# A change to a kernel

A Trainium2 kernel in Tile for eight cores. Each change is traced through the code before it is run; then its result is given, and at the end why.

## The inputs

From the reference program:

~~~python
D_MODEL = 2048
BATCH = 1
SEQ = 256
DEPTH = 2
CHUNK = 64
QB = 128
HEAD_DIM = 64
A_HEADS = 16
A_KV_HEADS = 4
WINDOW = 128
WINDOW_CHUNKS = WINDOW // CHUNK
B_HEADS = 16
KV_RANK = 256
IDX_HEADS = 8
IDX_DIM = 64
TOPK_MAX = 256
C_HEADS = 16
C_HEAD_DIM = 128
NUM_BUCKETS = 32
MAX_DISTANCE = 128
D_FF = 5632
CONV_W = 3
EPS = 1e-6
N_EVEN = (DEPTH + 1) // 2
N_ODD = DEPTH // 2
EVEN_SPLITS = (A_HEADS * HEAD_DIM, A_KV_HEADS * HEAD_DIM, A_KV_HEADS * HEAD_DIM,
               B_HEADS * HEAD_DIM, KV_RANK, IDX_HEADS * IDX_DIM, IDX_DIM, IDX_HEADS)
EVEN_IN = sum(EVEN_SPLITS)
MIX_WIDTH_EVEN = (A_HEADS + B_HEADS) * HEAD_DIM
MIX_WIDTH_ODD = C_HEADS * C_HEAD_DIM
kernel_name = 'hybrid_chunk_causal_swa_dsa_stickbreak_convffn'
_drawn_inputs = setup_float32
def setup_float32(seed: int = 0) -> dict:
    key = jax.random.key(0)
    ks = jax.random.split(key, 21)
    D = D_MODEL
    def nrm(k, shape, scale):
        return jax.random.normal(k, shape, jnp.float32) * scale
    return {
        'x': nrm(ks[0], (BATCH, SEQ, D), 1.0),
        'c': nrm(ks[1], (BATCH, D), 1.0),
        'rel_bias': nrm(ks[2], (NUM_BUCKETS, A_HEADS + B_HEADS), 0.5),
        'ada_w': nrm(ks[3], (DEPTH, D, 6 * D), D ** -0.5),
        'ada_b': nrm(ks[4], (DEPTH, 6 * D), 0.02),
        'norm_mix_g': 1.0 + nrm(ks[5], (DEPTH, D), 0.02),
        'norm_ffn_g': 1.0 + nrm(ks[6], (DEPTH, D), 0.02),
        'ev_w_in': nrm(ks[7], (N_EVEN, D, EVEN_IN), D ** -0.5),
        'ev_kv_norm_g': 1.0 + nrm(ks[8], (N_EVEN, KV_RANK), 0.02),
        'ev_w_uk': nrm(ks[9], (N_EVEN, B_HEADS, HEAD_DIM, KV_RANK), KV_RANK ** -0.5),
        'ev_w_uv': nrm(ks[10], (N_EVEN, B_HEADS, KV_RANK, HEAD_DIM), KV_RANK ** -0.5),
        'ev_sinks': nrm(ks[11], (N_EVEN, A_HEADS), 0.5),
        'ev_w_out': nrm(ks[12], (N_EVEN, MIX_WIDTH_EVEN, D), MIX_WIDTH_EVEN ** -0.5),
        'od_w_in': nrm(ks[13], (N_ODD, D, 3 * MIX_WIDTH_ODD), D ** -0.5),
        'od_w_out': nrm(ks[14], (N_ODD, MIX_WIDTH_ODD, D), MIX_WIDTH_ODD ** -0.5),
        'ffn_w_up': nrm(ks[15], (DEPTH, D, 2 * D_FF), D ** -0.5),
        'ffn_conv_w': nrm(ks[16], (DEPTH, CONV_W, 2 * D_FF), CONV_W ** -0.5),
        'ffn_conv_b': nrm(ks[17], (DEPTH, 2 * D_FF), 0.02),
        'ffn_w_down': nrm(ks[18], (DEPTH, D_FF, D), D_FF ** -0.5),
        'final_g': 1.0 + nrm(ks[19], (D,), 0.02),
    }
def setup_float32(seed=0):
    import zlib
    import numpy as np
    out = dict(_drawn_inputs(seed))
    spreads = {}
    factors = {'norm_mix_g': 3.079,
     'norm_ffn_g': 3.011,
     'ev_kv_norm_g': 8.0,
     'ev_sinks': 64.0,
     'ffn_conv_b': 3.607,
     'final_g': 8.296}
    for name, (base, spread) in spreads.items():
        noise = np.random.default_rng([zlib.crc32(name.encode()), seed]).standard_normal(out[name].shape)
        drawn = base * np.exp(spread * noise) if base else spread * noise
        out[name] = __import__('jax').numpy.asarray(drawn.astype(out[name].dtype))
    for name, factor in factors.items():
        out[name] = (out[name] * factor).astype(out[name].dtype)
    return out
def setup_inputs():
    return {k: jnp.asarray(v).astype(jnp.bfloat16) for k, v in setup_float32(0).items()}
~~~

## The kernel

This version passes the check below. Parts that the changes do not touch are left out, as marked.

~~~python
import numpy as np
import ml_dtypes
from concourse import mybir, masks
import concourse.bass as bass
BF, F32, F16 = mybir.dt.bfloat16, mybir.dt.float32, mybir.dt.float16
AF = mybir.ActivationFunctionType
OP = mybir.AluOpType
AX = mybir.AxisListType
ET = mybir.EngineType
EPS = 1e-6
OFF = (0, 128, 320, 448, 576, 256)
NEG = -1e30
_RUNS = [(15, 165),
         (14, 27), (13, 18), (12, 14), (11, 9), (10, 7), (9, 4), (8, 4), (7, 1), (6, 1), (5, 1), (4, 1), (3, 1), (2, 1), (1, 1), (0, 1), (17, 1), (18, 1), (19, 1), (20, 1), (21, 1), (22, 1), (23, 1), (24, 4), (25, 4), (26, 7), (27, 9), (28, 14), (29, 18), (30, 27), (31, 38)]
_BUCKETS = [b for b, n in _RUNS for _ in range(n)]
def input_shard_spec():
    a = ("core_a", "core_b", "hbm")
    return {
        "x": (None, None, a),
        "norm_mix_g": (None, a), "norm_ffn_g": (None, a), "final_g": (a,),
        "ev_w_uk": (None, a, None, None), "ev_w_uv": (None, a, None, None), "ev_sinks": (None, a),
        "ev_w_out": (None, None, a), "od_w_out": (None, None, a),
        "ffn_w_down": (None, a, None),
    }
def _tables():
# ... lines 26 to 31 left out
    ones = np.ones((128, 128))
    tab = np.concatenate([ident, anti, nlow, strict, dmask, ones, -ones], axis=1)
    onehot = np.zeros((32, 384))
    onehot[np.array(_BUCKETS), np.arange(384)] = 1.0
    ch = np.arange(256) // 64
    valid = np.where(ch[None, :] <= ch[:, None], 0.0, NEG).astype(np.float32)
    sel = np.tile(np.eye(32), (4, 1))
    pick = np.zeros((4, 2, 16, 2, 2, 8))
    for h in range(4):
        for b in range(2):
            for g in range(2):
                pick[h, b, :, g, b, 4 * g + h] = 8.0 ** -1.5
    spread = np.zeros((128, 128))
    spread[:16] = np.tile(np.eye(16), (1, 8))
    sel = np.ascontiguousarray(np.concatenate([sel, pick.reshape(128, 32), spread], axis=1)).astype(np.float32)
    bf = lambda a: np.ascontiguousarray(a).astype(ml_dtypes.bfloat16)
    return bf(tab), bf(onehot), np.ascontiguousarray(valid), sel
def kernel(tc, ins, outs):
    nc = tc.nc
    V, S, T, G, SP = nc.vector, nc.scalar, nc.tensor, nc.gpsimd, nc.sync
    out = outs[0]
# ... lines 53 to 56 left out
    with ExitStack() as es:
        P = es.enter_context(tc.sbuf_pool(name="p", bufs=1))
        W = es.enter_context(tc.sbuf_pool(name="w", bufs=1))
        A = es.enter_context(tc.sbuf_pool(name="a", bufs=2))
        PS = es.enter_context(tc.psum_pool(name="ps", bufs=1))
        def pt(shape, dt, name):
            return P.tile(shape, dt, name=name)
        def at(shape, dt, name, bufs=2):
            size = (4 if dt == F32 else 2) * int(np.prod(shape[1:]))
            for lim, n in ((512, 8), (1024, 8), (2048, 5)):
                if size <= lim and size > lim // 8:
                    t = A.tile([128, lim // 4], F32, name=name, tag=f"t{lim}", bufs=n)[0:shape[0]]
                    if dt != F32:
                        t = t.bitcast(dt)
                    t = t[:, 0:int(np.prod(shape[1:]))]
                    if len(shape) == 3:
                        t = t.rearrange("p (a b) -> p a b", a=shape[1])
                    return t
            return A.tile(shape, dt, name=name, tag=name, bufs=bufs)
        def ps(dt=F32, tag="mm", bufs=4, n=None):
            n = n or (512 if dt == F32 else 1024)
            return PS.tile([128, n], dt, name="ps_" + tag, tag=tag, bufs=bufs)
        def pss():
            return ps(tag="st", bufs=2)
        def psa(dt=F32):
            return ps(dt=dt, tag="at", bufs=2)
        es.enter_context(tc.manual_schedule(engines={ET.PE, ET.SP, ET.Pool}))
        S.preload_act_table_set("natural_log_exp_and_others")
# ... lines 85 to 87 left out
        def one(dst, src):
            d = SP.dma_start(out=dst, in_=src)
            if len(recent) >= ahead[0]:
                tc.add_manual_dep(d.ins, recent[-ahead[0]].ins.name,
                                  mybir.DependencyInfo(mybir.DependencyClass.Sync, mybir.DependencyReason.DATA),
                                  reason="limit the loads in flight")
            recent.append(d)
            if small and len(recent) > 7:
                small.pop(0)()
        def wdma(dst, src, parts=2):
            parts = parts * split[0] if parts == 2 else parts
            n = dst.shape[1] // parts
            for i in range(parts):
                one(dst[:, n * i:n * i + n], src[:, n * i:n * i + n])
        def w4(shape, name, tag="w4"):
            return W.tile(shape, BF, name=name, tag=tag, bufs={"w4": 8, "ada": 4, "dn": 5}[tag])
        def wu(i, name):
            return W.tile([128, 8, (320, 384)[i]], BF, name=name, tag=f"wu{i}", bufs=4)
        busy = pt([128, 512], BF, "busy")
        V.memset(busy[:], 1.0)
        def warm(n):
            p = ps()
            for _ in range(n):
                T.matmul(p[:], busy[:, 0:128], busy[:], start=True, stop=True)
        pid = SP.partition_id()
        xin = pt([128, 2, 256], BF, "xin")
        S.dma_start(out=xin[:], in_=ins["x"][0].rearrange("(t p) f -> p t f", p=128))
        tab = pt([128, 7, 128], BF, "tab")
        S.dma_start(out=tab[:, 0], in_=tab_d[:, 0:128])
        c16 = pt([16, 128], BF, "c16")
        S.dma_start(out=c16[:], in_=ins["c"][0].rearrange("(k p) -> k p", p=128))
        ident, anti, nlow, strict, dmask, ones, nones = [tab[:, i] for i in range(7)]
        rows = pt([18, 256], BF, "rows")
        def later(dst, src):
            def go():
                with nc.allow_non_contiguous_dma(reason="small columns"):
                    SP.dma_start(out=dst, in_=src)
            small.append(go)
        S.dma_start(out=rows[12:14], in_=ins["norm_mix_g"][:, :])
        S.dma_start(out=rows[14:16], in_=ins["norm_ffn_g"][:, :])
        S.dma_start(out=rows[16:17], in_=ins["final_g"].rearrange("(o f) -> o f", o=1))
        S.dma_start(out=rows[17:18], in_=ins["ev_kv_norm_g"][:, :])
# ... lines 130 to 132 left out
        sel, pick, spread = selt[:, 0:32], selt[:, 32:64].rearrange("p (g c) -> p g c", g=2), selt[0:16, 64:192]
# ... lines 134 to 154 left out
        def load_ada(l, j):
            ts = []
            for i in range(2):
                t = w4([128, 8, 256], f"ada{l}{j}{i}", "ada")
                wdma(t[:], ada_v[:, l, 8 * i:8 * i + 8, j, bass.ds(pid * 256, 256)])
                ts.append(t)
            return ts
# ... lines 162 to 166 left out
        w_ix = pt([128, 2, 584], BF, "w_ix")
# ... lines 168 to 174 left out
        w_qa = w4([128, 16, 128], "w_qa")
        w_qb = w4([128, 16, 128], "w_qb")
# ... lines 177 to 181 left out
        def load_out(name, src):
            v = src.rearrange("(k p) f -> p k f", p=128)
            ts = []
            for i in range(2):
                t = w4([128, 8, 256], f"{name}{i}")
                wdma(t[:], v[:, 8 * i:8 * i + 8])
                ts.append(t)
            return ts
        up_v = ins["ffn_w_up"].rearrange("l (k p) (g f) -> p l k g f", p=128, g=2)
        def load_up(l, ps_=(0, 1)):
            ts = {}
            for i in ps_:
                c0, cn_ = ((0, 320), (320, 384))[i]
                for g in range(2):
                    for kc in range(2):
                        n = f"up{l}{i}{g}{kc}"
                        t = wu(i, n)
                        wdma(t[:], up_v[:, l, 8 * kc:8 * kc + 8, g, bass.ds(pid * 704 + c0, cn_)], parts=4)
                        ts[i, g, kc] = t
            return ts
        def up_w(up, g, k, c0, n):
            i = 0 if c0 < 320 else 1
            c0 -= 320 * i
            return up[i, g, k // 8][:, k % 8, c0:c0 + n]
        dn5 = pt([128, 2048], BF, "dn5")
        V.memset(dn5[64:128], 0.0)
        def load_down(l):
            ts = [None] * 6
            for k in (0, 1, 2, 3, 5, 4):
                n = 128 if k < 5 else 64
                t = w4([128, 2048], f"dn{l}{k}", "dn") if k < 5 else dn5
                wdma(t[0:n], ins["ffn_w_down"][l, OFF[k]:OFF[k] + n])
                ts[k] = t
            return ts
# ... lines 216 to 236 left out
        V.memset(epst[:], EPS)
        def stt(out_, in0, scalar, in1, op0, op1):
            V.scalar_tensor_tensor(out=out_, in0=in0, scalar=scalar, in1=in1, op0=op0, op1=op1)
        HM = pt([128, 8, 2, 256], F16, "HM")
        HL = pt([128, 8, 2, 256], BF, "HL")
        HF = pt([128, 8, 2, 256], F16, "HF")
        FR = HL[:].rearrange("p a b f -> p (a b f)").rearrange("p (h c R f) -> p h c R f", h=2, c=2, R=8)
        FIN = HM[:].rearrange("p a b f -> p (a b f)").bitcast(BF).rearrange("p (h c R f) -> p h c R f", h=2, c=2, R=8)
        SSQ = pt([8, 4, 128], F32, "SSQ")
        WIP = pt([16, 8, 2, 8], F32, "WIP")
        MK = pt([128, 2, 256], BF, "MK")
        FS = pt([128, 2, 8, 1], F32, "FS")
        OB = pt([128, 2, 8, 2, 128], F16, "OB")
        OBv = [OB[:, h] for h in range(2)]
        QIP = OB[0:64].rearrange("p a b c d -> p (a b c d)").bitcast(F32).rearrange("p (R h b q) -> p R h b q", R=8, h=8, b=2)
        KIP = HL[0:64].rearrange("p a b f -> p (a b f)").bitcast(F32).rearrange("p (R k) -> p R k", R=8)
        groups = [list(range(8))]
        shared = [HM[:], HL[:], HF[:], OB[:], SSQ[:], WIP[:], MK[:], FS[:]]
        cc = es.enter_context(tc.collective(replica_groups=groups, shared_outs=shared, sems=44))
        used = [0]
        def bcast(dst, src, **kw):
            sem = cc.sems[used[0]]
            used[0] += 1
            cc.remote_dma_broadcast_einops(dst, src, remote_sem=sem, **kw)
            cc.wait_inc(sem, 16, acquire=[dst])
        x = pt([128, 2, 256], F32, "x")
        pst = ps(dt=BF)
        for ft in range(2):
            for t in range(2):
                T.transpose(pst[:, ft * 256 + t * 128: ft * 256 + t * 128 + 128], xin[:, t, ft * 128:ft * 128 + 128], ident)
        V.tensor_copy(x[:].rearrange("p a b -> p (a b)"), pst[:, 0:512])
        def norm_sq(hb, full=False):
            n = 256 if full else 128
            sl = slice(128 * hb, 128 * hb + n)
            sq = at([128, 2, n], F32 if full else BF, "sq")
            for ft in range(2):
                V.tensor_tensor(out=sq[:, ft], in0=x[:, ft, sl], in1=x[:, ft, sl], op=OP.mult)
            return sq
        def norm_ssq(sq, slot, full=False):
            n = 256 if full else 128
            p = pss()
            for ft in range(2):
                T.matmul(p[0:1, 0:n], ones1[:] if full else onesb[:], sq[:, ft], start=(ft == 0), stop=(ft == 1))
            r = at([1, n], F32, "ssqrow")
            if slot == 1:
                S.activation(r, p[0:1, 0:n], AF.Copy)
            else:
                V.tensor_copy(r, p[0:1, 0:n])
            dst = SSQ[:, slot:slot + n // 128].rearrange("p a b -> p (a b)")
            bcast(dst, r, repeat="R p f -> S (R p) f")
            return dst
        def rstd_bc(src, n):
            p = pss()
            T.matmul(p[:, 0:n], ones8[:], src, start=True, stop=True)
            rs = at([128, n], F32, "rs")
            S.activation(rs, p[:, 0:n], AF.Ln, bias=epst[:], scale=1.0 / 2048)
            S.activation(rs, rs, AF.Exp, scale=-0.5)
            return rs
        src = norm_ssq(norm_sq(0, True), 0, True)
        cols = pt([128, 2, 18], F32, "cols")
        cf = pt([16, 128], F32, "cf")
        t1 = pt([16, 128], F32, "t1")
        V.tensor_copy(cf[:], c16[:])
        V.tensor_scalar(out=t1[:], in0=cf[:], scalar1=-80.0, scalar2=None, op0=OP.max)
# ... lines 301 to 303 left out
        V.tensor_tensor(out=cf[:], in0=cf[:], in1=t1[:], op=OP.mult)
# ... lines 305 to 308 left out
        V.tensor_tensor(out=cact[:, :, 1], in0=pc[:, 0:16], in1=cact[:, :, 0], op=OP.subtract)
        mods = pt([128, 12, 2], F32, "mods")
        gsc = pt([128, 4, 2], F32, "gsc")
        def mod(l, j):
            mod_ev(l, j, mod_mm(l, j))
        def mod_mm(l, j):
            ts = ada_t[l, j]
            pm = pss()
            n = 2 if l == 0 and j < 2 else 1
            for ft in range(2):
                for k in range(16):
                    T.matmul(pm[:, n * ft:n * ft + n], ts[k // 8][:, k % 8, ft * 128:ft * 128 + 128], cact[:, k, 0:n],
                             start=(k == 0), stop=(k == 15))
            return pm
        def mod_ev(l, j, pm):
            n = 2 if l == 0 and j < 2 else 1
            m = mods[:, l * 6 + j]
            if n == 2:
                V.tensor_reduce(out=m, in_=pm[:, 0:4].rearrange("p (a b) -> p a b", b=2), axis=AX.X, op=OP.add)
                V.tensor_tensor(out=m, in0=m, in1=cols[:, :, l * 6 + j], op=OP.add)
            else:
                V.tensor_tensor(out=m, in0=pm[:, 0:2], in1=cols[:, :, l * 6 + j], op=OP.add)
            if j in (1, 4):
                n = (12 if j == 1 else 14) + l
                stt(gsc[:, 2 * l + j // 4], m, 1.0, cols[:, :, n], OP.add, OP.mult)
        def M(l, j, ft):
            return mods[:, l * 6 + j, ft:ft + 1]
        def norm_h(src, l, which, hb, dst, mid_=None):
            sl = slice(128 * hb, 128 * hb + 128)
            rs = rstd_bc(src, 128)
            hf = at([128, 2, 128], F32, "hf")
            hi = at([128, 2, 128], F16, "hi")
            for ft in range(2):
                stt(hf[:, ft], x[:, ft, sl], gsc[:, 2 * l + which, ft:ft + 1], rs, OP.mult, OP.mult)
            if mid_:
                mid_()
            S.activation(hi[:, 0], hf[:, 0], AF.Identity, bias=M(l, 3 * which, 0))
            V.tensor_scalar(out=hi[:, 1], in0=hf[:, 1], scalar1=M(l, 3 * which, 1), scalar2=None, op0=OP.add)
            bcast(dst[:, :, :, sl], hi, repeat="R p t f -> S p R t f")
        warm(4)
        pst = ps(dt=BF)
        for ft in range(2):
            T.transpose(pst[:, ft * 32:ft * 32 + 18], rows[:, ft * 128:ft * 128 + 128], ident[0:18, 0:18])
        V.tensor_copy(cols[:], pst[:, 0:64].rearrange("p (a b) -> p a b", a=2)[:, :, 0:18])
        mod(0, 1)
        warm(1)
        rs0 = rstd_bc(src, 256)
        mod(0, 0)
        warm(6)
        hf0 = at([128, 2, 256], F32, "hf0")
        hi0 = at([128, 2, 256], F16, "hi0")
        lo0 = at([128, 2, 256], F16, "lo0")
        for ft in range(2):
            stt(hf0[:, ft], x[:, ft], gsc[:, 0, ft:ft + 1], rs0, OP.mult, OP.mult)
            S.activation(hi0[:, ft], hf0[:, ft], AF.Identity, bias=M(0, 0, ft))
            stt(lo0[:, ft], hf0[:, ft], M(0, 0, ft), hi0[:, ft], OP.add, OP.subtract)
        bcast(HM[:], hi0, repeat="R p t f -> S p R t f")
        qipv = HF[0:64].rearrange("p a b f -> p (a b f)").bitcast(F32).rearrange("p (b h q) -> p b h q", b=2, h=8)
        qip = [qipv[:, b] for b in range(2)]
        for pr2 in range(2):
            p = ps()
            for i in range(2):
                for n in range(4):
                    c = 128 * (2 * pr2 + i)
                    T.matmul(p[:, 256 * i:256 * i + 256], w_ix[:, n // 2, c:c + 128], (hi0, lo0)[n % 2][:, n // 2],
                             start=(n == 0), stop=(n == 3))
            for b in range(2):
                pv = p[:].rearrange("p (i b q) -> p i b q", i=2, b=2)[:, :, b]
                dv = qip[b][:, 4 * pr2:4 * pr2 + 4].rearrange("p (i o) q -> p i o q", o=2)
                S.activation(dv[:, :, 0], pv[0:64], AF.Copy)
                V.tensor_copy(dv[:, :, 1], pv[64:128])
        p = ps()
        for n in range(4):
            T.matmul(p[0:64, 0:256], w_ix[:, n // 2, 512:576], (hi0, lo0)[n % 2][:, n // 2], start=(n == 0), stop=(n == 3))
        for b in range(2):
            for n in range(4):
                T.matmul(p[:, 256 + 8 * b:264 + 8 * b], (hi0, lo0)[n % 2][:, n // 2, 128 * b:128 * b + 128], w_ix[:, n // 2, 576:584],
                         start=(n == 0), stop=(n == 3))
        kip = at([64, 256], F32, "kip")
        V.tensor_copy(kip, p[0:64, 0:256])
        wip = at([128, 2, 8], F32, "wip")
        V.tensor_copy(wip[:].rearrange("p a b -> p (a b)"), p[:, 256:272])
        for b in range(2):
            bcast(QIP[:, :, :, b], qip[b], rearrange="R d h (S q) -> S d R h q")
        bcast(KIP, kip, repeat="R d k -> S d R k")
        bcast(WIP[:], wip[:], rearrange="R (S q) b h -> S q R b h")
        def conv_cols(l, j, g):
            if j < 5:
                return [cw[:, j, l * 6 + t * 2 + g:l * 6 + t * 2 + g + 1] for t in range(3)] + \
                       [cw[:, j, 12 + 2 * l + g:13 + 2 * l + g]]
            return [cw[:, 6, l * 3 + t:l * 3 + t + 1] for t in range(3)] + [cw[:, 6, 6 + l:7 + l]]
        KA = [pt([128, 256], F16, f"KA{h}") for h in range(2)]
        KB = [pt([128, 256], F16, f"KB{h}") for h in range(2)]
        for h in range(2):
            V.memset(KA[h][64 * (1 - h):64 * (1 - h) + 64], 0.0)
            V.memset(KB[h][64 * (1 - h):64 * (1 - h) + 64], 0.0)
        VA = pt([128, 2, 192], F16, "VA")
        VB = pt([128, 2, 192], F16, "VB")
        V.memset(VA[:], 0.0)
        V.memset(VB[:], 0.0)
        cn = pt([128, 2, 256], F16, "cn")
        qa = pt([128, 256], F16, "qa")
        qb = pt([128, 256], F16, "qb")
        kvgc = cols[:, :, 17]
        ALL = slice(0, 256)
        st = {}
        def hk(H, k, sl):
            return H[:, k // 2, k % 2, sl]
        def l0_scores():
            QIs = at([64, 256], F32, "QIs")
            V.tensor_reduce(out=QIs, in_=QIP.rearrange("p R h b q -> p (h b q) R"), axis=AX.X, op=OP.add)
            pk = pss()
            for R in range(8):
                T.matmul(pk[0:64, 0:96], identf[0:64, 0:64], KIP[:, R, 0:96], start=(R == 0), stop=(R == 7))
            KIs = at([64, 256], F32, "KIs")
            S.activation(KIs[:, 0:96], pk[0:64, 0:96], AF.Copy)
            V.tensor_reduce(out=KIs[:, 96:256], in_=KIP[:, :, 96:256].rearrange("p R k -> p k R"), axis=AX.X, op=OP.add)
            w16 = at([16, 16], F32, "w16")
            V.tensor_reduce(out=w16[:], in_=WIP[:].rearrange("p R b h -> p (b h) R"), axis=AX.X, op=OP.add)
            pw = pss()
            T.matmul(pw[:, 0:16], spread, w16[:], start=True, stop=True)
            we = at([128, 2, 16], F32, "we")
            warm(2)
            for g in range(2):
                V.tensor_tensor(out=we[:, g], in0=pw[:, 0:16], in1=pick[:, g], op=OP.mult)
            wv = at([128, 2], F32, "wv")
            V.tensor_reduce(out=wv[:], in_=we[:], axis=AX.X, op=OP.add)
            p = psa()
            for g in range(2):
                T.matmul(p[:, 256 * g:256 * g + 256], QIs[:, 128 * g:128 * g + 128], KIs, start=True, stop=True)
            r = at([128, 2, 256], F32, "ridx")
            for g in range(2):
                V.tensor_scalar(out=r[:, g], in0=p[:, 256 * g:256 * g + 256], scalar1=0.0, scalar2=wv[:, g:g + 1], op0=OP.max, op1=OP.mult)
            st["r"] = r
        def l0_topk():
            r = st["r"]
            p2 = psa()
            for g in range(2):
                T.matmul(p2[0:32, 0:256], sel, r[:, g], start=(g == 0), stop=(g == 1))
            sc = at([32, 256], F32, "sc")
            V.tensor_tensor(out=sc, in0=p2[0:32, 0:256], in1=valid[:], op=OP.add)
            for i in range(8):
                m8 = at([32, 8], F32, "m8")
                V.max(out=m8[:], in_=sc)
                V.match_replace(out=sc, in_to_replace=m8[:], in_values=sc, imm_value=-3e38)
            V.tensor_scalar(out=sc, in0=sc, scalar1=-2e38, scalar2=NEG, op0=OP.is_gt, op1=OP.mult)
            mb = at([32, 256], BF, "mb")
            V.tensor_tensor(out=mb, in0=sc, in1=valid[:], op=OP.add)
            bcast(MK[:, 0, 0:128], mb[0:16, 0:128], repeat="R p f -> S (R p) f")
            bcast(MK[:, 1], mb[16:32], repeat="R p f -> S (R p) f")
        def l0_proj_c(lo, hi):
            if lo == 0:
                st["pcl"] = ps()
            pcl = st["pcl"]
            for n in range(lo, hi):
                rt, k = n // 16, n % 16
                T.matmul(pcl[:, 256 * rt:256 * rt + 256], w_cl[k // 8][:, k % 8, 128 * rt:128 * rt + 128], hk(HM, k, ALL),
                         start=(k == 0), stop=(k == 15))
            if hi == 32:
                craw = at([128, 2, 256], F32, "craw")
                csq = at([128, 2, 256], BF, "csq")
                S.activation(craw.rearrange("p a b -> p (a b)"), pcl[:], AF.Copy)
                S.activation(csq, craw, AF.Square)
                st["craw"], st["csq"] = craw, csq
        def l0_norm_c():
            p = pss()
            for rt in range(2):
                T.matmul(p[:, 0:256], ones, st["csq"][:, rt], start=(rt == 0), stop=(rt == 1))
            rs = at([128, 256], F32, "crs")
            S.activation(rs, p[:, 0:256], AF.Ln, bias=epst[:], scale=1.0 / 256)
            S.activation(rs, rs, AF.Exp, scale=-0.5)
            st["crs"] = rs
        def l0_cn():
            for rt in range(2):
                stt(cn[:, rt], st["craw"][:, rt], kvgc[:, rt:rt + 1], st["crs"], OP.mult, OP.mult)
        def l0_q(w, dst):
            pq = ps()
            for k in range(16):
                T.matmul(pq[:, 0:256], w[:, k], hk(HM, k, ALL), start=(k == 0), stop=(k == 15))
            S.activation(dst[:], pq[:, 0:256], AF.Copy, scale=0.125)
        def l0_kv():
            pq = ps()
            for k in range(16):
                T.matmul(pq[:, 0:256], w_kv[:, k], hk(HM, k, ALL), start=(k == 0), stop=(k == 15))
            kv = at([128, 256], F16, "kvt")
            S.activation(kv, pq[:, 0:256], AF.Copy)
            S.activation(KA[0][0:64, :], pq[0:64, 0:256], AF.Copy)
            S.activation(KA[1][64:128, :], pq[0:64, 0:256], AF.Copy)
            st["kv"] = kv
        def l0_va():
            pv = ps(F16)
            for b in range(2):
                T.transpose(pv[:, 128 * b:128 * b + 128], st["kv"][:, 128 * b:128 * b + 128], identh[:])
            S.activation(VA[:, :, 64:128], pv[:, 0:256].rearrange("p (b f) -> p b f", b=2)[:, :, 64:128], AF.Copy)
        def l0_kvb():
            pk = ps()
            for rt in range(2):
                T.matmul(pk[:, 0:256], ukT[:, rt], cn[:, rt], start=(rt == 0), stop=(rt == 1))
            for b in range(2):
                for rt in range(2):
                    T.matmul(pk[:, 256 + 128 * b:384 + 128 * b], cn[:, rt, 128 * b:128 * b + 128], uv[:, rt].rearrange("p h d -> p (h d)"),
                             start=(rt == 0), stop=(rt == 1))
            S.activation(KB[0][0:64, :], pk[0:64, 0:256], AF.Copy)
            V.tensor_copy(KB[1][64:128, :], pk[64:128, 0:256])
            for h in range(2):
                S.activation(VB[:, :, 128 * h:128 * h + 64],
                             pk[:, 256:512].rearrange("p (b f) -> p b f", b=2)[:, :, 64 * h:64 * h + 64], AF.Copy)
        opay = [None, None]
        class Attend:
            def __init__(self, hb, q, K, bt, dsa, Vp, vcols, slot):
                self.__dict__.update(hb=hb, q=q, K=K, bt=bt, dsa=dsa, Vp=Vp, vcols=vcols, slot=slot, nk=128 * (hb + 1))
            def scores(self):
                hb, nk = self.hb, self.nk
                sco = ps() if self.dsa else psa()
                self.sv = sco[:, 0:2 * nk].rearrange("p (h k) -> p h k", h=2)
                for h in range(2):
                    o = self.sv[:, h]
                    T.matmul(o, self.q[:, 128 * hb:128 * hb + 128], self.K[h][:, 0:nk], start=True, stop=False)
                    T.matmul(o, anti, BT[:, self.bt + h, 256 - nk:256], start=False, stop=not self.dsa)
                    if self.dsa:
                        T.matmul(o, ident, MK[:, hb, 0:nk], start=False, stop=True)
            def rowmax(self):
                self.nm = at([128, 2], F32, "nm", 4)
                V.tensor_reduce(out=self.nm[:], in_=self.sv, axis=AX.X, op=OP.max, negate=True)
                if not self.dsa:
                    V.tensor_tensor(out=self.nm[:], in0=self.nm[:], in1=nsink[:], op=OP.min)
            def exp(self):
                self.pr = at([128, 2, 256], F16, "pr")
                self.den = at([128, 2], F32, "den", 4)
                for h in range(2):
                    S.activation(self.pr[:, h, 0:self.nk], self.sv[:, h], AF.Exp, bias=self.nm[:, h:h + 1], accum_out=self.den[:, h:h + 1])
                if not self.dsa:
                    self.es = at([128, 2], F32, "es")
                    for h in range(2):
                        S.activation(self.es[:, h:h + 1], sinkf[:, h:h + 1], AF.Exp, bias=self.nm[:, h:h + 1])
            def scale(self):
                if not self.dsa:
                    V.tensor_tensor(out=self.den[:], in0=self.den[:], in1=self.es[:], op=OP.add)
                V.reciprocal(out=self.den[:], in_=self.den[:])
                for h in range(2):
                    pr = self.pr[:, h, 0:self.nk]
                    V.tensor_scalar(out=pr, in0=pr, scalar1=self.den[:, h:h + 1], scalar2=None, op0=OP.mult)
            def trans(self, dve=False):
                nkt = self.hb + 1
                ptp = psa(F16)
                for h in range(2):
                    for kt in range(nkt):
                        c = (h * nkt + kt) * 128
                        T.transpose(ptp[:, c:c + 128], self.pr[:, h, 128 * kt:128 * kt + 128], identh[:])
                self.pT = at([128, 4, 128], F16, "pT")
                dst = self.pT[:, 0:2 * nkt].rearrange("p a b -> p (a b)")
                if dve:
                    V.tensor_copy(dst, ptp[:, 0:2 * self.nk])
                else:
                    S.activation(dst, ptp[:, 0:2 * self.nk], AF.Copy)
            def out(self):
                hb, nkt = self.hb, self.hb + 1
                po = pss()
                n = 0
                for h in range(2):
                    for kt in range(nkt):
                        T.matmul(po[:, 0:128], self.Vp[:, kt, self.vcols[h]:self.vcols[h] + 128], self.pT[:, h * nkt + kt],
                                 start=(n == 0), stop=(n == 2 * nkt - 1))
                        n += 1
                if self.slot == 0:
                    opay[hb] = at([128, 2, 128], F16, "opay")
                V.tensor_copy(opay[hb][:, self.slot], po[:, 0:128])
                if self.slot == 1:
                    bcast(OBv[hb], opay[hb], repeat="R p t f -> S p R t f")
        def mix_out(l, hb, w, mid_=None):
            sl = slice(128 * hb, 128 * hb + 128)
            p = ps()
            for ft in range(2):
                for k in range(16):
                    R, t = (k % 8, k // 8) if l == 0 else (k // 2, k % 2)
                    T.matmul(p[:, 128 * ft:128 * ft + 128], w[k // 8][:, k % 8, 128 * ft:128 * ft + 128], OBv[hb][:, R, t],
                             start=(k == 0), stop=(k == 15))
            if mid_:
                mid_()
            for ft in range(2):
                stt(x[:, ft, sl], p[:, 128 * ft:128 * ft + 128], M(l, 2, ft), x[:, ft, sl], OP.mult, OP.add)
        mid = [pt([128, 6, 128], F16, f"mid{h}") for h in range(2)]
        for h in range(2):
# ... lines 592 to 594 left out
        def pu():
            turn[0] += 1
            return psa() if turn[0] % 3 == 2 else ps()
        def ffn_up(l, hb, up, js, hook=None, flush=False):
            lo = 0 if hb == 0 else 126
            n = 128 if hb == 0 else 130
            off = n - 128
            def tap(p, acc, c, d, dst=None):
                dst = acc if dst is None else dst
                if hb == 0:
                    stt(dst[:, d:128], p[:, 0:128 - d], c, acc[:, d:128], OP.mult, OP.add)
                    if dst is not acc:
                        V.tensor_copy(dst[:, 0:d], acc[:, 0:d])
                else:
                    stt(dst, p[:, 2 - d:130 - d], c, acc, OP.mult, OP.add)
            def first(p, acc, cs):
                S.activation(acc, p[:, off:off + 128], AF.Identity, scale=cs[2], bias=cs[3])
            def clamp(g, np_):
                t = at([128, 128], F16, "gt")
                V.tensor_scalar(out=t[0:np_], in0=g, scalar1=-80.0, scalar2=None, op0=OP.max)
                return t[0:np_]
            def later_gate(dst, t, g, v):
                e = at([128, 128], F32, "acce")[0:t.shape[0]]
                pend_e.append(lambda: S.activation(e, t, AF.Exp, scale=-1.0))
                pend_e.append(lambda: S.activation(e, e, AF.Ln, bias=1.0))
                pend_e.append(lambda: S.activation(t, e, AF.Exp, scale=-1.0))
                pend_m.append(lambda: V.tensor_tensor(out=v, in0=g, in1=v, op=OP.mult))
                pend_m.append(lambda: V.tensor_tensor(out=dst, in0=t, in1=v, op=OP.mult))
            def step(q, n=1):
                for _ in range(min(n, len(q))):
                    q.pop(0)()
# ... lines 626 to 689 left out
        def ffn_sum(l, hb, c):
            sl = slice(128 * hb, 128 * hb + 128)
            p = pss()
            for R in range(8):
                T.matmul(p[:, 0:128], FR[:, hb, c, R], ident, start=(R == 0), stop=(R == 7))
            stt(x[:, c, sl], p[:, 0:128], M(l, 5, c), x[:, c, sl], OP.mult, OP.add)
        KT = pt([128, 2, 256], F16, "KT")
        VC = pt([128, 2, 256], F16, "VC")
        QT = [None, None]
        def l1_q(hb, wq, hook=None):
            sl = slice(128 * hb, 128 * hb + 128)
            QT[hb] = at([128, 2, 128], F16, "QT")
            pq = ps()
            for h in range(2):
                for k in range(16):
                    T.matmul(pq[:, 128 * h:128 * h + 128], wq[k // 8][:, k % 8, 128 * h:128 * h + 128], hk(HM, k, sl),
                             start=(k == 0), stop=(k == 15))
                if hook and h == 0:
                    hook()
            S.activation(QT[hb].rearrange("p a b -> p (a b)"), pq[:, 0:256], AF.Copy, scale=128.0 ** -0.5)
        def l1_k(hb, wk):
            sl = slice(128 * hb, 128 * hb + 128)
            pk = ps()
            for h in range(2):
                for k in range(16):
                    T.matmul(pk[:, 128 * h:128 * h + 128], wk[k // 8][:, k % 8, 128 * h:128 * h + 128], hk(HM, k, sl),
                             start=(k == 0), stop=(k == 15))
            V.tensor_copy(KT[:, :, sl], pk[:, 0:256].rearrange("p (a b) -> p a b", a=2))
        def l1_v(hb, wv, hook=None):
            sl = slice(128 * hb, 128 * hb + 128)
            pv = ps()
            for k in range(16):
                T.matmul(pv[:, 0:256], hk(HM, k, sl), wv[k // 8][:, k % 8], start=(k == 0), stop=(k == 15))
                if hook and k == 10:
                    hook()
            V.tensor_copy(VC[:, hb], pv[:, 0:256])
# ... lines 726 to 772 left out
        def final_pre(hb):
            sl = slice(128 * hb, 128 * hb + 128)
            sq = at([128, 2, 128], BF, "sq")
            S.activation(sq[:], x[:, :, sl], AF.Square)
            xg = at([128, 2, 128], BF, "xg2")
            for c in range(2):
                V.tensor_scalar(out=xg[:, c], in0=x[:, c, sl], scalar1=cols[:, c, 16:17], scalar2=None, op0=OP.mult)
            return sq, xg
# ... lines 781 to 794 left out
        def final_send(hb, c):
            sl = slice(128 * hb, 128 * hb + 128)
            xg = at([128, 128], BF, "xg")
            pf = psa(BF)
            V.tensor_scalar(out=xg, in0=x[:, c, sl], scalar1=cols[:, c, 16:17], scalar2=None, op0=OP.mult)
            T.transpose(pf[:, 0:128], xg, ident)
            xt = at([128, 128], BF, "xt")
            S.activation(xt, pf[:, 0:128], AF.Copy)
            bcast(FIN[:, hb, c], xt, repeat="R p f -> S p R f")
        def final_end():
            sl = slice(128, 256)
            xg = at([128, 128], BF, "xg")
            V.tensor_scalar(out=xg, in0=x[:, 1, sl], scalar1=cols[:, 1, 16:17], scalar2=None, op0=OP.mult)
            sq = at([128, 2, 128], BF, "sq")
            S.activation(sq[:], x[:, :, sl], AF.Square)
            p = pss()
            pf = psa(BF)
            T.transpose(pf[:, 0:128], xg, ident)
            for ft in range(2):
                T.matmul(p[:, 0:1], sq[:, ft], ones[:, 0:1], start=(ft == 0), stop=(ft == 1))
            xt = at([128, 128], BF, "xt")
            r = at([128, 1], F32, "fssq")
            S.activation(xt, pf[:, 0:128], AF.Copy)
            V.tensor_copy(r[:], p[:, 0:1])
            bcast(FS[:, 1], r[:], repeat="R p o -> S p R o")
            bcast(FIN[:, 1, 1], xt, repeat="R p f -> S p R f")
        def final_out(hb):
            s = at([128, 1], F32, "fs")
            V.tensor_reduce(out=s[:], in_=FS[:, hb].rearrange("p r o -> p (r o)"), axis=AX.X, op=OP.add)
            S.activation(s[:], s[:], AF.Ln, bias=epst[:], scale=1.0 / 2048)
            S.activation(s[:], s[:], AF.Exp, scale=-0.5)
            o = w4([128, 2048], f"o{hb}")
            ov = o[:].rearrange("p (R c f) -> p c R f", R=8, c=2)
            V.tensor_scalar(out=ov[:, 0], in0=FIN[:, hb, 0], scalar1=s[:], scalar2=None, op0=OP.mult)
            V.tensor_scalar(out=ov[:, 1, 0:5], in0=FIN[:, hb, 1, 0:5], scalar1=s[:], scalar2=None, op0=OP.mult)
            S.activation(ov[:, 1, 5:8], FIN[:, hb, 1, 5:8], AF.Copy, scale=s[:])
            SP.dma_start(out=out[0, 128 * hb:128 * hb + 128, :], in_=o[:])
        es.enter_context(tc.manual_schedule(engines={ET.Activation, ET.DVE}))
        A0, A1 = [Attend(hb, qa, KA, 0, False, VA, (64, 0), 0) for hb in range(2)]
        B0, B1 = [Attend(hb, qb, KB, 2, True, VB, (0, 64), 1) for hb in range(2)]
        pst = ps()
        T.matmul(pst[0:4, 0:384], rb[:], oneh[:], start=True, stop=True)
        ubf = pt([4, 384], BF, "ubf")
        S.activation(ubf[:], pst[0:4, 0:384], AF.Copy)
        u_d = tc.dram_tile([4, 384], BF, name="u_d")
        G.dma_start(out=u_d[:], in_=ubf[:])
        BT = pt([128, 4, 256], BF, "BT")
        ud = u_d[:]
        G.dma_start(out=BT[:], in_=bass.AP(ud.tensor, ud.offset, [[1, 128], [384, 4], [1, 256]]))
        warm(6)
        l0_proj_c(0, 32)
        warm(3)
        l0_scores()
        warm(3)
        l0_topk()
        sinkf = pt([128, 2], F32, "sinkf")
        nsink = pt([128, 2], F32, "nsink")
        S.activation(sinkf[:], sinks[:], AF.Copy)
        S.activation(nsink[:], sinks[:], AF.Copy, scale=-1.0)
        ukT = pt([128, 2, 128], BF, "ukT")
        pst = ps(dt=BF)
        for t in range(2):
            T.transpose(pst[:, t * 128:t * 128 + 128], uk[:, t * 128:t * 128 + 128], ident)
        S.activation(ukT[:].rearrange("p a b -> p (a b)"), pst[:, 0:256], AF.Copy)
        l0_norm_c()
        warm(4)
        l0_q(w_qa, qa)
        l0_kv()
        l0_q(w_qb, qb)
        l0_va()
        S.activation(BT[64:128, 0:2, 192:256], BT[64:128, 0:2, 192:256], AF.Copy, bias=NEG, scale=0.0)
        S.activation(BT[0:64, 0:2, 0:64], BT[0:64, 0:2, 0:64], AF.Copy, bias=NEG, scale=0.0)
        pm = mod_mm(0, 2)
        A0.scores()
        A1.scores()
        l0_cn()
        A0.rowmax()
        l0_kvb()
        A1.rowmax()
        A0.exp()
        B0.scores()
        B1.scores()
        A0.scale()
        B0.rowmax()
        A0.trans()
        B0.exp()
        B0.scale()
        A1.exp()
        A0.out()
        B0.trans(True)
        B1.rowmax()
        mod_ev(0, 2, pm)
        B0.out()
        A1.scale()
        B1.exp()
        A1.trans()
        warm(2)
        B1.scale()
        mod(0, 4)
        A1.out()
        B1.trans()
        mix_out(0, 0, w_out0)
        s0 = norm_sq(0)
        B1.out()
        warm(2)
        s0 = norm_ssq(s0, 2)
        warm(3)
        mod(0, 3)
        warm(3)
        for i in range(2):
            V.tensor_copy(cvr[:, 704 + 64 * i:768 + 64 * i], cvr[:, 256:320])
        cw = pt([128, 7, 16], F32, "cw")
        pst = ps(dt=BF)
        for j in range(6):
            c0 = OFF[j] if j < 5 else 704
            T.transpose(pst[:, j * 16:j * 16 + 16], cvr[:, c0:c0 + 128], ident[0:16, 0:16])
        V.tensor_copy(cw[:, 0:6].rearrange("p a b -> p (a b)"), pst[:, 0:96])
        for g in range(2):
            V.tensor_copy(cw[64 * g:64 * g + 64, 6, 0:8], cw[64 * g:64 * g + 64, 5, g:16:2])
        norm_h(s0, 0, 1, 0, HF)
        odv = ins["od_w_in"][0].rearrange("(k p) (j f) -> p k j f", p=128, j=3)
        od = []
# ... lines 917 to 930 left out
        S_ = {}
        def go(name, slot):
            def f():
                S_[name] = norm_ssq(S_[name], slot)
            return f
        mix_out(0, 1, w_out0)
        S_["b"] = norm_sq(1)
        warm(3)
        go("b", 3)()
        warm(2)
        ffn_up(0, 0, up0, [0])
        ffn_up(0, 0, up0, [1], lambda: norm_h(S_["b"], 0, 1, 1, HF))
        ffn_up(0, 0, up0, [5, 2, 3, 4])
        ffn_up(0, 1, up0, [0, 1, 5], flush=True)
# ... lines 945 to 950 left out
        def sums_a():
            ffn_sum(0, 0, 0)
            ffn_sum(0, 0, 1)
            S_["a"] = norm_sq(0)
# ... lines 955 to 1014 left out
~~~

## The check

Each version is built for the chip and then run in the instruction-level simulator with its race detector on. The run must end, and the outputs must be finite and agree with the reference within bounds. A version can fail by a data race, a semaphore race, a deadlock, NaN or inf, wrong values, a read of memory that it has not written, or a refusal by the build. The simulator fills memory that was never written with NaN and refuses most reads of bytes that still belong to an earlier tile. Tile gives a tile its slot at its first write; tiles of one tag take their slots in the order in which the code first writes them, while other ready work may be reordered; a deadlock over slots is found when the kernel is built.

## Change 1, to the kernel above

~~~diff
--- before.py
+++ after.py
@@ -40,7 +40,7 @@
     for h in range(4):
         for b in range(2):
             for g in range(2):
-                pick[h, b, :, g, b, 4 * g + h] = 8.0 ** -1.5
+                pick[h, b, :, g, b, 2 * h + g] = 8.0 ** -1.5
     spread = np.zeros((128, 128))
     spread[:16] = np.tile(np.eye(16), (1, 8))
     sel = np.ascontiguousarray(np.concatenate([sel, pick.reshape(128, 32), spread], axis=1)).astype(np.float32)
@@ -248,7 +248,7 @@
         FS = pt([128, 2, 8, 1], F32, "FS")
         OB = pt([128, 2, 8, 2, 128], F16, "OB")
         OBv = [OB[:, h] for h in range(2)]
-        QIP = OB[0:64].rearrange("p a b c d -> p (a b c d)").bitcast(F32).rearrange("p (R h b q) -> p R h b q", R=8, h=8, b=2)
+        QIP = OB[0:64].rearrange("p a b c d -> p (a b c d)").bitcast(F32).rearrange("p (o R c q) -> p o R c q", o=2, R=8, c=8)
         KIP = HL[0:64].rearrange("p a b f -> p (a b f)").bitcast(F32).rearrange("p (R k) -> p R k", R=8)
         groups = [list(range(8))]
         shared = [HM[:], HL[:], HF[:], OB[:], SSQ[:], WIP[:], MK[:], FS[:]]
@@ -363,8 +363,15 @@
             S.activation(hi0[:, ft], hf0[:, ft], AF.Identity, bias=M(0, 0, ft))
             stt(lo0[:, ft], hf0[:, ft], M(0, 0, ft), hi0[:, ft], OP.add, OP.subtract)
         bcast(HM[:], hi0, repeat="R p t f -> S p R t f")
-        qipv = HF[0:64].rearrange("p a b f -> p (a b f)").bitcast(F32).rearrange("p (b h q) -> p b h q", b=2, h=8)
-        qip = [qipv[:, b] for b in range(2)]
+        qipv = HF[0:64].rearrange("p a b f -> p (a b f)").bitcast(F32).rearrange("p (o c q) -> p o c q", o=2, c=8)
+        p = ps()
+        for b in range(2):
+            for n in range(4):
+                T.matmul(p[:, 8 * b:8 + 8 * b], (hi0, lo0)[n % 2][:, n // 2, 128 * b:128 * b + 128], w_ix[:, n // 2, 576:584],
+                         start=(n == 0), stop=(n == 3))
+        wip = at([128, 2, 8], F32, "wip")
+        V.tensor_copy(wip[:].rearrange("p a b -> p (a b)"), p[:, 0:16])
+        bcast(WIP[:], wip[:], rearrange="R (S q) b h -> S q R b h")
         for pr2 in range(2):
             p = ps()
             for i in range(2):
@@ -372,26 +379,17 @@
                     c = 128 * (2 * pr2 + i)
                     T.matmul(p[:, 256 * i:256 * i + 256], w_ix[:, n // 2, c:c + 128], (hi0, lo0)[n % 2][:, n // 2],
                              start=(n == 0), stop=(n == 3))
-            for b in range(2):
-                pv = p[:].rearrange("p (i b q) -> p i b q", i=2, b=2)[:, :, b]
-                dv = qip[b][:, 4 * pr2:4 * pr2 + 4].rearrange("p (i o) q -> p i o q", o=2)
-                S.activation(dv[:, :, 0], pv[0:64], AF.Copy)
-                V.tensor_copy(dv[:, :, 1], pv[64:128])
+            dv = [qipv[:, o, 4 * pr2:4 * pr2 + 4].rearrange("p c q -> p (c q)") for o in range(2)]
+            S.activation(dv[0], p[0:64], AF.Copy)
+            V.tensor_copy(dv[1], p[64:128])
         p = ps()
         for n in range(4):
             T.matmul(p[0:64, 0:256], w_ix[:, n // 2, 512:576], (hi0, lo0)[n % 2][:, n // 2], start=(n == 0), stop=(n == 3))
-        for b in range(2):
-            for n in range(4):
-                T.matmul(p[:, 256 + 8 * b:264 + 8 * b], (hi0, lo0)[n % 2][:, n // 2, 128 * b:128 * b + 128], w_ix[:, n // 2, 576:584],
-                         start=(n == 0), stop=(n == 3))
         kip = at([64, 256], F32, "kip")
         V.tensor_copy(kip, p[0:64, 0:256])
-        wip = at([128, 2, 8], F32, "wip")
-        V.tensor_copy(wip[:].rearrange("p a b -> p (a b)"), p[:, 256:272])
-        for b in range(2):
-            bcast(QIP[:, :, :, b], qip[b], rearrange="R d h (S q) -> S d R h q")
+        for o in range(2):
+            bcast(QIP[:, o], qipv[:, o], rearrange="R d c (S q) -> S d R c q")
         bcast(KIP, kip, repeat="R d k -> S d R k")
-        bcast(WIP[:], wip[:], rearrange="R (S q) b h -> S q R b h")
         def conv_cols(l, j, g):
             if j < 5:
                 return [cw[:, j, l * 6 + t * 2 + g:l * 6 + t * 2 + g + 1] for t in range(3)] + \
@@ -414,31 +412,34 @@
         st = {}
         def hk(H, k, sl):
             return H[:, k // 2, k % 2, sl]
-        def l0_scores():
+        def l0_wv():
+            w16 = at([16, 16], F32, "w16")
+            V.tensor_reduce(out=w16[:], in_=WIP[:].rearrange("p R b h -> p (b h) R"), axis=AX.X, op=OP.add)
+            pw = pss()
+            T.matmul(pw[:, 0:16], spread, w16[:], start=True, stop=True)
+            we = at([128, 2, 16], F32, "we")
+            for g in range(2):
+                V.tensor_tensor(out=we[:, g], in0=pw[:, 0:16], in1=pick[:, g], op=OP.mult)
+            wv = at([128, 2], F32, "wv")
+            V.tensor_reduce(out=wv[:], in_=we[:], axis=AX.X, op=OP.add)
+            st["wv"] = wv
+        def l0_keys():
             QIs = at([64, 256], F32, "QIs")
-            V.tensor_reduce(out=QIs, in_=QIP.rearrange("p R h b q -> p (h b q) R"), axis=AX.X, op=OP.add)
+            for o in range(2):
+                V.tensor_reduce(out=QIs[:, 128 * o:128 * o + 128], in_=QIP[:, o].rearrange("p R c q -> p (c q) R"), axis=AX.X, op=OP.add)
             pk = pss()
             for R in range(8):
                 T.matmul(pk[0:64, 0:96], identf[0:64, 0:64], KIP[:, R, 0:96], start=(R == 0), stop=(R == 7))
             KIs = at([64, 256], F32, "KIs")
             S.activation(KIs[:, 0:96], pk[0:64, 0:96], AF.Copy)
             V.tensor_reduce(out=KIs[:, 96:256], in_=KIP[:, :, 96:256].rearrange("p R k -> p k R"), axis=AX.X, op=OP.add)
-            w16 = at([16, 16], F32, "w16")
-            V.tensor_reduce(out=w16[:], in_=WIP[:].rearrange("p R b h -> p (b h) R"), axis=AX.X, op=OP.add)
-            pw = pss()
-            T.matmul(pw[:, 0:16], spread, w16[:], start=True, stop=True)
-            we = at([128, 2, 16], F32, "we")
-            warm(2)
-            for g in range(2):
-                V.tensor_tensor(out=we[:, g], in0=pw[:, 0:16], in1=pick[:, g], op=OP.mult)
-            wv = at([128, 2], F32, "wv")
-            V.tensor_reduce(out=wv[:], in_=we[:], axis=AX.X, op=OP.add)
+            st["QIs"], st["KIs"] = QIs, KIs
+        def l0_scores():
             p = psa()
-            for g in range(2):
-                T.matmul(p[:, 256 * g:256 * g + 256], QIs[:, 128 * g:128 * g + 128], KIs, start=True, stop=True)
             r = at([128, 2, 256], F32, "ridx")
             for g in range(2):
-                V.tensor_scalar(out=r[:, g], in0=p[:, 256 * g:256 * g + 256], scalar1=0.0, scalar2=wv[:, g:g + 1], op0=OP.max, op1=OP.mult)
+                T.matmul(p[:, 256 * g:256 * g + 256], st["QIs"][:, 128 * g:128 * g + 128], st["KIs"], start=True, stop=True)
+                V.tensor_scalar(out=r[:, g], in0=p[:, 256 * g:256 * g + 256], scalar1=0.0, scalar2=st["wv"][:, g:g + 1], op0=OP.max, op1=OP.mult)
             st["r"] = r
         def l0_topk():
             r = st["r"]
@@ -454,6 +455,9 @@
             V.tensor_scalar(out=sc, in0=sc, scalar1=-2e38, scalar2=NEG, op0=OP.is_gt, op1=OP.mult)
             mb = at([32, 256], BF, "mb")
             V.tensor_tensor(out=mb, in0=sc, in1=valid[:], op=OP.add)
+            st["mb"] = mb
+        def l0_mask():
+            mb = st["mb"]
             bcast(MK[:, 0, 0:128], mb[0:16, 0:128], repeat="R p f -> S (R p) f")
             bcast(MK[:, 1], mb[16:32], repeat="R p f -> S (R p) f")
         def l0_proj_c(lo, hi):
@@ -480,7 +484,7 @@
             st["crs"] = rs
         def l0_cn():
             for rt in range(2):
-                stt(cn[:, rt], st["craw"][:, rt], kvgc[:, rt:rt + 1], st["crs"], OP.mult, OP.mult)
+                G.scalar_tensor_tensor(out=cn[:, rt], in0=st["craw"][:, rt], scalar=kvgc[:, rt:rt + 1], in1=st["crs"], op0=OP.mult, op1=OP.mult)
         def l0_q(w, dst):
             pq = ps()
             for k in range(16):
@@ -509,7 +513,7 @@
                     T.matmul(pk[:, 256 + 128 * b:384 + 128 * b], cn[:, rt, 128 * b:128 * b + 128], uv[:, rt].rearrange("p h d -> p (h d)"),
                              start=(rt == 0), stop=(rt == 1))
             S.activation(KB[0][0:64, :], pk[0:64, 0:256], AF.Copy)
-            V.tensor_copy(KB[1][64:128, :], pk[64:128, 0:256])
+            S.activation(KB[1][64:128, :], pk[64:128, 0:256], AF.Copy)
             for h in range(2):
                 S.activation(VB[:, :, 128 * h:128 * h + 64],
                              pk[:, 256:512].rearrange("p (b f) -> p b f", b=2)[:, :, 64 * h:64 * h + 64], AF.Copy)
@@ -550,7 +554,7 @@
                     V.tensor_scalar(out=pr, in0=pr, scalar1=self.den[:, h:h + 1], scalar2=None, op0=OP.mult)
             def trans(self, dve=False):
                 nkt = self.hb + 1
-                ptp = psa(F16)
+                ptp = ps(F16) if self.dsa else psa(F16)
                 for h in range(2):
                     for kt in range(nkt):
                         c = (h * nkt + kt) * 128
@@ -841,12 +845,14 @@
         BT = pt([128, 4, 256], BF, "BT")
         ud = u_d[:]
         G.dma_start(out=BT[:], in_=bass.AP(ud.tensor, ud.offset, [[1, 128], [384, 4], [1, 256]]))
-        warm(6)
-        l0_proj_c(0, 32)
-        warm(3)
+        l0_wv()
+        l0_proj_c(0, 16)
+        l0_keys()
+        l0_proj_c(16, 20)
         l0_scores()
-        warm(3)
+        l0_proj_c(20, 26)
         l0_topk()
+        l0_proj_c(26, 32)
         sinkf = pt([128, 2], F32, "sinkf")
         nsink = pt([128, 2], F32, "nsink")
         S.activation(sinkf[:], sinks[:], AF.Copy)
@@ -856,48 +862,46 @@
         for t in range(2):
             T.transpose(pst[:, t * 128:t * 128 + 128], uk[:, t * 128:t * 128 + 128], ident)
         S.activation(ukT[:].rearrange("p a b -> p (a b)"), pst[:, 0:256], AF.Copy)
+        l0_q(w_qa, qa)
         l0_norm_c()
-        warm(4)
-        l0_q(w_qa, qa)
+        l0_cn()
         l0_kv()
-        l0_q(w_qb, qb)
         l0_va()
         S.activation(BT[64:128, 0:2, 192:256], BT[64:128, 0:2, 192:256], AF.Copy, bias=NEG, scale=0.0)
         S.activation(BT[0:64, 0:2, 0:64], BT[0:64, 0:2, 0:64], AF.Copy, bias=NEG, scale=0.0)
-        pm = mod_mm(0, 2)
+        l0_kvb()
+        l0_q(w_qb, qb)
         A0.scores()
         A1.scores()
-        l0_cn()
+        l0_mask()
+        pm = mod_mm(0, 2)
         A0.rowmax()
-        l0_kvb()
-        A1.rowmax()
         A0.exp()
         B0.scores()
         B1.scores()
+        A1.rowmax()
+        B0.rowmax()
         A0.scale()
-        B0.rowmax()
+        B0.exp()
         A0.trans()
-        B0.exp()
+        B1.rowmax()
         B0.scale()
+        A0.out()
         A1.exp()
-        A0.out()
         B0.trans(True)
-        B1.rowmax()
+        B1.exp()
+        A1.scale()
         mod_ev(0, 2, pm)
         B0.out()
-        A1.scale()
-        B1.exp()
         A1.trans()
-        warm(2)
         B1.scale()
         mod(0, 4)
         A1.out()
         B1.trans()
         mix_out(0, 0, w_out0)
-        s0 = norm_sq(0)
+        s0 = norm_ssq(norm_sq(0), 2)
         B1.out()
         warm(2)
-        s0 = norm_ssq(s0, 2)
         warm(3)
         mod(0, 3)
         warm(3)
~~~

### Trace

**Step 1. The hunks in order.**
- `pick`: the head index becomes `2 * h + g`.
- `QIP`: view of OB partitions 0:64, now `(o R c q)`.
- Projection: `qipv` is `(o c q)`. The `wip` matmuls and the WIP `bcast` move ahead of the query matmuls. `dv` is two contiguous [64, 512] copies per `pr2`. QIP is sent per `o`.
- `l0_scores` splits into `l0_wv`, `l0_keys` and `l0_scores`, passing values through `st`. `warm(2)` goes.
- `l0_topk` splits, and `l0_mask` holds the two MK sends.
- `l0_cn` moves from DVE to Pool.
- `KB[1]` copy moves from DVE to ScalarE.
- `trans`: B tiles take tag "mm" instead of "at".
- The main sequence is reordered, with `l0_proj_c` cut at 16, 20, 26, 32. `norm_ssq` precedes `B1.out`.

**Step 2. Does the new head layout match the new `pick`?**
The `w_ix` column block `128*(2*pr2+i)` holds heads `4*pr2+2i` (PSUM partitions 0:64) and the next one (64:128). `dv[o]` copies 512 columns in order (i, b, q), so c = 4·pr2 + 2i + b, and the head is 2·(c//2) + o.
First trip, pr2=0, i=0: c=0,1 are head o, blocks 0 and 1. Last, pr2=1, i=1: c=6,7 are head 6+o.
`QIs` column is 128·o + 16·c + q. The matmul for g takes o=g, so partition 16c+q is `pick` index (h=c//2, b=c%2, q). Its head is 2h+g, exactly `pick[h, b, :, g, b, 2 * h + g]`. `sel` sums partitions equal modulo 32, which is 16b+q, unchanged in meaning. The index closes.

**Step 3. Shapes of the views.**
OB per partition is 2·8·2·128 F16 = 8192 bytes = 2048 F32. With o=2, R=8, c=8, q=16, and 2·8·8·16 = 2048. HF is 8·2·256 F16 = 2048 F32, so 2·8·128 fits `qipv`.
The send `"R d c (S q) -> S d R c q"` gives core S [64, 8, 16] from each R, landing in `QIP[:, o]`, a contiguous 1024-F32 half. Both halves are sent. The reduction over `"p R c q -> p (c q) R"` has c stride 16 and q stride 1, so they merge into 128 columns. All 256 `QIs` columns are written.

**Step 4. The early `wip` block.**
`p[:, 8 * b:8 + 8 * b]` is 0:8 for b=0 and 8:16 for b=1. The copy reads 0:16, all written. Both groups lie in one bank, and the second `start=True` clears bits, not data. The first group has ended by then, so nothing is overwritten.
The send has a semaphore of its own from `used[0]`. The count is still three sends (two QIP, KIP) plus WIP, as before, and every core takes them in the same new order.

**Step 5. Can `pcl` be damaged by cutting it?**
`st["pcl"]` is made at lo=0, and `hi == 32` is reached only by (26, 32). n=0..15 fills rt 0. n=16 starts rt 1 in (16, 20), with k=0, and its start flag meets a finished rt 0. n=20..25 and 26..31 continue with k up to 15 and stop. Between the cuts the PE writes only "st" and "at" tiles, which are other banks. The chain survives.

**Step 6. `l0_scores` alternates matmul and DVE read on one bank.**
g=0 writes columns 0:256, DVE reads them, then g=1 writes 256:512. A matmul beside that read would collide by bank and quadrant, per the Trainium skill's PSUM page. Both accesses belong to the same PSUM tile `p`, so Tile serializes the same-bank pair. The g=1 start leaves the g=0 data intact. No collision results, only a wait.

**Step 7. Is Pool legal for `l0_cn`?**
Operands: `craw` F32, `kvgc` from `cols` F32 [128,1], `crs` F32, and `cn` F16, all SBUF. `craw` comes from ScalarE's copy out of `pcl`. None is PSUM, which Pool could not touch. The Trainium skill does not say whether this two-operator form is accepted on GPSIMD. It describes elementwise work there as slow, not forbidden, so this stays a residual risk.
`l0_kvb` reads `cn` on PE. The write is to a tracked tile, so Tile places the cross-engine wait.

**Step 8. Does Pool's order make a cycle?**
If the sends are issued on Pool, the MK send now stands behind `l0_cn`. `l0_cn` waits for `crs`, thus for ScalarE's Ln and Exp, thus for `l0_norm_c` matmuls and `csq`. None of these reads MK. On PE, `l0_kvb` waits for `cn`, and B0.scores, the first reader of MK, stands after `l0_mask`. Every core follows this order, so no ring of waits forms.

**Step 9. Remote overwriting of QIP by `opay`.**
QIP lies in OB, and B0.out sends into OB[:, 0]. May a fast core write before a slow core has reduced QIP? B0.out depends on B0.scores, which reads `MK[:, 0]`, assembled from all eight cores. Each core's `mb` follows its own `r`, both `QIs` reductions and both score matmuls. So the slow core's QIP reads end before its MK part is sent. Deferring `l0_mask` only lengthens that chain. The HF source is likewise safe: its QIP sends must arrive before any `mb` exists.

**Step 10. PSUM slots.**
"at" (2): scores p, p2, A0.sco, A1.sco, then A0.ptp, which takes A0.sco's slot after A0.exp, earlier in code. A1.ptp follows A0's copy.
"mm" (4): pk, qb's pq, B0.sco, B1.sco, then B0.ptp; pk and pq are emptied by earlier ScalarE copies. B1.ptp and `mix_out` follow B0's release.
"st" (2): `pm` lives from `mod_mm(0, 2)` to `mod_ev`, and A0.po is the only other tile between. B0.po comes after `mod_ev`. No slot waits on a later instruction.

**Step 11. SBUF slots.**
t1024 (8): QIs, KIs, sc, csq, crs, then pr and pT tiles. QIs, KIs and sc have their last readers before A0.exp. t512 (8): we, mb, kvt, opay0, opay1, sq, ssqrow fit. t2048 (5): ridx now precedes craw, with hf0 and older tiles already read. `nm` and `den` have 4 buffers for four Attend objects; `es` needs two.

**Step 12. Attention order.**
DVE: A0.rowmax, A1.rowmax, B0.rowmax, A0.scale, B1.rowmax, B0.scale, A0 copy, B0 pT copy, A1.scale. ScalarE: A0.exp, B0.exp, A0 pT, A1.exp, B1.exp, A1 pT. Each exp has its rowmax earlier, each scale its exp, and A1.trans follows A1.scale. Both orders are consistent with PE's.

**Step 13. Tail.**
`KB[1]` uses partitions 64:128 on both sides, legal for ScalarE. `norm_sq(0)` reads `x` after `mix_out`. `norm_ssq` slot 2 precedes B1.out on every core and reads nothing of it. `norm_h(s0, ...)` still receives the SSQ slice.

**Step 14. Forecast.**
No fault followed from any step. The riskiest new access is the reuse of OB under the new QIP halves, closed by `T.matmul(o, ident, MK[:, hb, 0:nk], ...)` preceding B0.out on every core. What remains is builder acceptance of the Pool form in `l0_cn`. The change is forecast to pass.

Verdict before the run: it passes the check (chance of passing: 83 in 100).

### Result

The version was refused by the build.

~~~text
ValueError: I-656: Engine Pool is invalid for TensorScalarPtr instruction. Must be DVE. A scalar_tensor_tensor runs only on the Vector engine (DVE), and the compiler refuses the program. Use nc.vector.scalar_tensor_tensor
~~~

## Trying a fix

The message says that Pool cannot run TensorScalarPtr and that a scalar_tensor_tensor belongs to DVE. Step 7 had left exactly this question open. The change rewrote the line in `l0_cn` from `stt(...)`, which calls `V.scalar_tensor_tensor`, to `G.scalar_tensor_tensor`; with `for rt in range(2)` it builds the form twice. SBUF operands do not help, because the refusal concerns the instruction and its engine. No other printed `G.` line is a compute instruction; they are DMA starts. The repair has to supply the same multiply by `kvgc` and `st["crs"]`. Restoring `stt` in that line does so in fp32 with one rounding into `cn`, while the earlier place of `l0_cn` and the rest of the reordering stay. Splitting the product to keep Pool would need further instructions and their acceptance.

~~~diff
--- before.py
+++ after.py
@@ -485,5 +485,5 @@
         def l0_cn():
             for rt in range(2):
-                G.scalar_tensor_tensor(out=cn[:, rt], in0=st["craw"][:, rt], scalar=kvgc[:, rt:rt + 1], in1=st["crs"], op0=OP.mult, op1=OP.mult)
+                stt(cn[:, rt], st["craw"][:, rt], kvgc[:, rt:rt + 1], st["crs"], OP.mult, OP.mult)
         def l0_q(w, dst):
             pq = ps()
~~~

The only printed scalar_tensor_tensor on Pool disappears, so the refusal should go. DVE now meets `l0_cn` after `l0_topk` and before `A0.rowmax`; it waits there for `crs`, whose matmuls and ScalarE work stand earlier and need no later DVE result, so no cycle follows. No tile or semaphore is added. The refusal came before simulation, so a race, a slot deadlock or wrong values from the large reordering could still show, which is the main risk. Chance of passing: 88 in 100.

The patched version passed the check.

The run confirms the cause and the repair: with the product back on DVE the version builds and passes, though it was not run on a chip. The patch cures the fault for the check and adds no extra ordering. It gives up one part of the change, Pool's share in `l0_cn`, so that product again takes its turn in DVE's order; the rest of the change stays. The printed code shows no other place to mend.

## Why change 1 failed

The deciding rule comes from the build's message: a `scalar_tensor_tensor` runs only on the Vector engine. Dtypes, shapes and memory play no part in it. Before the change, the helper `stt`, whose body is `V.scalar_tensor_tensor`, protected this line, because every printed use of the form went through it.

On a chip. The build refuses this version, so no program exists and nothing reaches a chip.

The trace in hindsight. Step 7 went wrong. It showed that all operands lie in SBUF, but set the instruction form aside as "a residual risk"; step 14 named it again and still forecast a pass. Operand memory was settled, while the engine's list of instructions was left open. The printed code gave a warning: before the change the printed two-operator `tensor_scalar` calls are on `V` as well, and the only printed calls on `G` are `G.dma_start`. That is a warning rather than proof; the rule itself stands in the message.

Step 10 follows the "st" tag only as far as B0.po and leaves out the `mod(0, 4)` tile, A1.po, the `norm_ssq` tile and B1.po. This does not change the verdict, and the patched version passed with the slots as the change left them.

The last sentence of step 9 is too strong. One core's `mb` shows only that the QIP slices sent to that core have arrived. It is the mask gathered from all eight cores that shows every slice has arrived, and the writes into HF come after `B0.scores` has read it, so the step's conclusion holds.

To carry over. When a change moves a compute call to Pool, check that this very instruction form exists there, separately from operand memory and dtype; `scalar_tensor_tensor` is Vector-only.
